# A change to a kernel

A Trainium2 kernel in Tile. Each change is traced through the code before it is run; then its result is given, and at the end why.

## The inputs

From the reference program:

~~~python
D_MODEL = 1024
BATCH = 1
SEQ = 256
DEPTH = 2
N_MIXERS = 3
D_PLE = 256
NORM_EPS = 1e-6
Q_BLOCK = 128
NEG_INF = -1e30
MLA_HEADS = 16
MLA_Q_RANK = 384
MLA_KV_RANK = 256
MLA_NOPE = 64
MLA_ROPE = 32
MLA_V = 64
ROPE_THETA = 10000.0
DIL_PATTERNS = ((128, 1), (512, 4), (2048, 16))
DIL_GROUPS = len(DIL_PATTERNS)
DIL_HEADS = 16
DIL_HEAD_DIM = 64
REL_BUCKETS = 32
REL_MAX_DIST = 2048
FOX_HEADS = 16
FOX_HEAD_DIM = 64
D_FF = -(-8 * D_MODEL // (3 * 256)) * 256
kernel_name = 'hybrid_mla_dilated_fox_trunk'
_drawn_inputs = setup_inputs
def setup_inputs(seed: int = 0) -> dict:
    key = jax.random.key(seed)
    ks = jax.random.split(key, 20)
    f32 = jnp.float32
    n_a, n_b, n_c = (len(range(m, DEPTH, N_MIXERS)) for m in range(N_MIXERS))
    def dense(k, shape):
        return jax.random.normal(k, shape, f32) * shape[-2] ** -0.5
    def gain(k, shape):
        return 1.0 + 0.1 * jax.random.normal(k, shape, f32)
    x = jax.random.normal(ks[0], (BATCH, SEQ, D_MODEL), f32)
    p = jax.random.normal(ks[1], (DEPTH, BATCH, SEQ, D_PLE), f32)
    offsets = jax.random.randint(ks[2], (BATCH, 1), 0, 4096, jnp.int32)
    positions = (offsets + jnp.arange(SEQ, dtype=jnp.int32)[None, :]).astype(jnp.int32)
    norm_g = gain(ks[3], (DEPTH, 4, D_MODEL))
    ffn_w_in = dense(ks[4], (DEPTH, D_MODEL, 2 * D_FF))
    ffn_w_out = dense(ks[5], (DEPTH, D_FF, D_MODEL))
    ple_w_proj = dense(ks[6], (DEPTH, D_PLE, D_MODEL))
    ple_w_gate = dense(ks[7], (DEPTH, D_MODEL, D_MODEL))
    rel_bias = 0.5 * jax.random.normal(ks[8], (REL_BUCKETS, DIL_GROUPS * DIL_HEADS), f32)
    mla_w_a = dense(ks[9], (n_a, D_MODEL, MLA_Q_RANK + MLA_KV_RANK + MLA_ROPE))
    mla_q_norm = gain(ks[10], (n_a, MLA_Q_RANK))
    mla_kv_norm = gain(ks[11], (n_a, MLA_KV_RANK))
    mla_w_uq = dense(ks[12], (n_a, MLA_Q_RANK, MLA_HEADS * (MLA_NOPE + MLA_ROPE)))
    mla_w_ukv = dense(ks[13], (n_a, MLA_KV_RANK, MLA_HEADS * (MLA_NOPE + MLA_V)))
    mla_w_o = dense(ks[14], (n_a, MLA_HEADS * MLA_V, D_MODEL))
    dil_w_qkv = dense(ks[15], (n_b, D_MODEL, DIL_GROUPS * 3 * DIL_HEADS * DIL_HEAD_DIM))
    dil_w_o = dense(ks[16], (n_b, DIL_HEADS * DIL_HEAD_DIM, D_MODEL))
    fox_w_qkvf = dense(ks[17], (n_c, D_MODEL, 3 * FOX_HEADS * FOX_HEAD_DIM + FOX_HEADS))
    fox_b_f = jax.random.uniform(ks[18], (n_c, FOX_HEADS), f32, 1.0, 5.0)
    fox_w_o = dense(ks[19], (n_c, FOX_HEADS * FOX_HEAD_DIM, D_MODEL))
    return {'x': x, 'p': p, 'positions': positions, 'norm_g': norm_g,
            'ffn_w_in': ffn_w_in, 'ffn_w_out': ffn_w_out,
            'ple_w_proj': ple_w_proj, 'ple_w_gate': ple_w_gate, 'rel_bias': rel_bias,
            'mla_w_a': mla_w_a, 'mla_q_norm': mla_q_norm, 'mla_kv_norm': mla_kv_norm,
            'mla_w_uq': mla_w_uq, 'mla_w_ukv': mla_w_ukv, 'mla_w_o': mla_w_o,
            'dil_w_qkv': dil_w_qkv, 'dil_w_o': dil_w_o,
            'fox_w_qkvf': fox_w_qkvf, 'fox_b_f': fox_b_f, 'fox_w_o': fox_w_o}
def setup_inputs(seed=0):
    import zlib
    import numpy as np
    out = dict(_drawn_inputs(seed))
    spreads = {}
    factors = {}
    for name, (base, spread) in spreads.items():
        noise = np.random.default_rng([zlib.crc32(name.encode()), seed]).standard_normal(out[name].shape)
        drawn = base * np.exp(spread * noise) if base else spread * noise
        out[name] = jnp.asarray(drawn.astype(out[name].dtype))
    for name, factor in factors.items():
        out[name] = (out[name] * factor).astype(out[name].dtype)
    return out
~~~

## The kernel

This version passes the check below. Parts that the changes do not touch are left out, as marked.

~~~python
import math
from contextlib import ExitStack
import numpy as np
import concourse.bass as bass
import concourse.tile as tile
from concourse import mybir
from concourse._compat import with_exitstack
F32 = mybir.dt.float32
F32R = mybir.dt.float32r
I32 = mybir.dt.int32
AF = mybir.ActivationFunctionType
ALU = mybir.AluOpType
T = 256
D = 1024
KT = 8
FF = 2816
NF = FF // 128
HEADS = 16
EPS = 1e-6
NEG = -1e30
NG = 3
DIL = (1, 4, 16)
SPAN = (128, 128, 128)
INV = [1.0, 0.5623413324356079, 0.3162277638912201, 0.17782793939113617, 0.10000000149011612,
# ... lines 25 to 42 stand in the diff
def weight_plan(a):
    def tiles(w):
        k, n = w.shape
        return w.reshape(k // 128, 128, n).transpose(1, 0, 2)
# ... lines 47 to 50 left out
    out = []
    def square(tag, w):
# ... lines 53 to 59 stand in the diff
    def ffn(i):
        win = tiles(a["ffn_w_in"][i])
# ... lines 62 to 64 left out
        first = np.concatenate([*gu(0), *gu(1)], axis=2)
# ... lines 66 to 79 left out
    first = np.concatenate([wa[:, :, 384:640], rope, rope, rope, rope], axis=2)
# ... lines 81 to 104 left out
    for j in range(HEADS // 2):
        if j == 0:
            first = np.concatenate([qk(0, 0, 0), qk(0, 1, 0), qk(1, 0, 0), qk(1, 1, 0)], axis=2)
# ... lines 108 to 116 left out
    ple(1, 0)
    ffn(1)
    return out
def plan_units(widths):
# ... lines 121 to 138 stand in the diff
        for u, (i, n, w, off) in enumerate(self.units):
            c = 0
            for k in range(n):
                self.unit_of[i + k] = (u, c)
                c += widths[i + k]
        self.raw = {}
        self.loaded = 0
# ... lines 146 to 152 stand in the diff
            return
        u = self.loaded
        i, n, w, off = self.units[u]
        t = self.pool.tile([128, 2048], F32, tag="raw", bufs=self.NRAW, name=f"raw{u}")
        src = bass.AP(tensor=self.dram.tensor, offset=self.dram.offset + off, ap=[[w, 128], [1, w]])
        self.nc.sync.dma_start(t[:, :w], src)
        self.raw[u] = t
        self.loaded += 1
    def prep(self):
        i = self.prepped
        u, c = self.unit_of[i]
        while self.loaded <= u:
            self.load()
        w = self.widths[i]
# ... lines 167 to 178 stand in the diff
            self.prep()
    def next(self, tag, ahead=None, keep=False):
        i = self.cur
        assert self.tags[i] == tag, (i, self.tags[i], tag)
        if not keep:
            self.live = i
        self.top_up(self.ahead if ahead is None else ahead)
        self.cur += 1
        return self.tiles.pop(i)
class Bank:
    def __init__(self, t):
        self.t = t
        self.fresh = True
    def first(self):
# ... lines 193 to 232 stand in the diff
    flip = cst[:, C_J:C_J + 128]
# ... lines 234 to 252 stand in the diff
            self.acc = sb("acc", [128, T], bufs=2)
        def add(self, src, eng):
            if self.n == 0:
                A.activation(self.acc, src, AF.Square)
            else:
                s = sb("sq", [128, T], bufs=3)
                A.activation(s, src, AF.Square)
                if self.n == 1:
                    V.scalar_tensor_tensor(self.acc, self.acc, D * EPS / 128, s, op0=ALU.add, op1=ALU.add)
                else:
                    eng.tensor_tensor(self.acc, self.acc, s, op=ALU.add)
            self.n += 1
    def colsum(b, acc, c0=0):
        for t in range(2):
            mm(b, b.t[:, c0 + t:c0 + t + 1], acc[:, t * 128:(t + 1) * 128], ones)
    def powcol(src, tag="rcol"):
        r = sb(tag, [128, 2], bufs=2)
        V.tensor_copy(r, src)
        G.tensor_tensor(r, r, mhalf, op=ALU.pow)
        return r
    def bcast(b, r, idm, c0=256):
# ... lines 274 to 313 stand in the diff
            for o in range(2):
                for k in range(2):
                    c = k * 512 + (2 * q + o) * 128
                    mm3(b, b.t[:, o * T:(o + 1) * T], ch[0][:, c:c + 128], ch[1][:, c:c + 128],
# ... lines 318 to 335 stand in the diff
            ch = ws.next("wa_ko", ahead=3)
        for o in range(3):
# ... lines 338 to 360 stand in the diff
            A.activation(x_[0][:, tl + k], src, AF.Copy, scale=cst[:, gcol + k:gcol + k + 1])
            V.scalar_tensor_tensor(x_[1][:, tl + k], src, cst[:, gcol + k:gcol + k + 1],
                                   x_[0][:, tl + k].bitcast(F32), op0=ALU.mult, op1=ALU.subtract)
# ... lines 364 to 366 left out
            else:
                A.activation(s, src, AF.Square)
                V.tensor_add(acc_, acc_, s)
    ckv = (sb("ckvh", [128, 2, T], F32R, pool=mp), sb("ckvl", [128, 2, T], F32R, pool=mp))
    cq = (sb("cqh", [128, 3, T], F32R, pool=mp), sb("cql", [128, 3, T], F32R, pool=mp))
    acckv = sb("acckv", [128, T], pool=mp)
# ... lines 373 to 388 stand in the diff
    colsum(bs2, acckv)
    pw2 = sb("pw2", [128, 2])
    V.tensor_mul(pw2, pw, pw)
    def second(s2, n):
        v = sb("v2", [128, 2], bufs=2)
        V.scalar_tensor_tensor(v, s2, 1024.0 / n, pw2, op0=ALU.mult, op1=ALU.mult)
        V.tensor_scalar(v, v, EPS, None, op0=ALU.add)
        r = powcol(v, "r2")
        V.scalar_tensor_tensor(r, r, 32.0, pw, op0=ALU.mult, op1=ALU.mult)
        return r
    rkv = second(bs2.t[:, 0:2], 256)
# ... lines 400 to 423 stand in the diff
        for o in range(4):
            if o % 2 == 0:
                bu.append(bank())
            for k in range(2):
                w0 = k * 512 + o * 128
                mm3(bu[-1], bu[-1].t[:, (o % 2) * T:(o % 2 + 1) * T], ch[0][:, w0:w0 + 128],
                    ch[1][:, w0:w0 + 128], ckv[0][:, k], ckv[1][:, k])
            if o == 0 and c == 0:
                V.tensor_copy(rbkv, bcast(bs2, rkv, ident))
            if o == 1 and c == 0:
# ... lines 434 to 446 stand in the diff
            b = bank()
            for k in range(2):
                sl = slice(t * 128, (t + 1) * 128)
# ... lines 450 to 459 stand in the diff
        a2 = sb("u2", [128, T], pool=mp, bufs=2)
        V.tensor_mul(a1, qr, cos)
        V.tensor_mul(a2, b.t[:, T:], sin)
        for s in range(4):
            G.tensor_tensor(q96[64:96, 4 * c + s, :], a1[s * 32:(s + 1) * 32], a2[s * 32:(s + 1) * 32], op=ALU.add)
    for c in range(4):
        if c % 2 == 0:
            ch = ws.next("uqr")
# ... lines 468 to 474 left out
        if len(rots) > 1:
            pc, pqr, pb = rots.pop(0)
            mm(pb, pb.t[:, T:], rotm, pqr)
            rope_finish(pc, pqr, pb)
    uqc = [None]
    def uq_nope(j):
# ... lines 481 to 517 stand in the diff
        pt = sb("mpt", [128, 384], bufs=2, pool=mp)
        A.activation(pt, b.t[:, :384], AF.Copy)
        mPT[hd] = pt
    ot = new_x()
    def m_av(hd):
# ... lines 523 to 526 left out
        pt = mPT.pop(hd)
# ... lines 528 to 535 left out
    for st_ in range(HEADS + 3):
        if st_ < HEADS:
            m_score(st_)
            if st_ % 2 == 0 and st_ // 2 + 1 < HEADS // 2:
                uq_nope(st_ // 2 + 1)
        if 0 <= st_ - 2 < HEADS:
# ... lines 542 to 555 stand in the diff
        pf = sb("pf", [128, 2, T], pool=fp)
        nc.gpsimd.dma_start(pf, pT[i])
        px = (sb("ph", [128, 2, T], F32R, pool=fp), sb("pl", [128, 2, T], F32R, pool=fp))
# ... lines 559 to 568 stand in the diff
            if k % 2 == 0:
                ch = ws.next("w_in_ko")
            for f in range(2):
                for o in range(2):
                    c = (k % 2) * 512 + (2 * f + o) * 128
# ... lines 574 to 582 stand in the diff
                gb[f] = bank()
            c = ws.next("w_u" if o else "w_g")
            for k in range(KT):
                mm3(gb[f], gb[f].t[:, o * T:(o + 1) * T], c[0][:, k * 128:(k + 1) * 128],
                    c[1][:, k * 128:(k + 1) * 128], x[0][:, k], x[1][:, k])
        def act(f):
# ... lines 589 to 595 left out
            uh = sb("uh", [128, T], F32R, bufs=5, pool=fp)
            ul = sb("ul", [128, T], F32R, bufs=5, pool=fp)
            A.activation(uh, sg, AF.Copy)
# ... lines 599 to 606 stand in the diff
        half(2, 1)
        V.tensor_copy(rbs, bcast(bst, r, ident32))
        for f in range(3):
            act(f)
        for f in range(3, NF):
            half(f, 0)
            half(f, 1)
            if f - 3 < NF - 4:
# ... lines 615 to 617 left out
                u.pop(f - 3)
            act(f)
        last = []
# ... lines 621 to 646 stand in the diff
        if k == 0:
            x1[0] = new_x()
            x1[1] = Acc()
# ... lines 650 to 674 stand in the diff
                                       ap=[[1, 128], [384, 6], [1, T]]))
        return t
    biases = {0: load_bias(0), 1: load_bias(1)}
    x, acc = x1
# ... lines 679 to 681 left out
    def qk_evac(j, g, b):
        V.tensor_mul(dQK[j][:, g, 0].rearrange("p (t i) -> p t i", t=2)[:, :, ::-1],
                     b.t[:, :T].rearrange("p (t i) -> p t i", t=2), rbd.rearrange("p (t i) -> p t i", t=2))
        V.tensor_mul(dQK[j][:, g, 1], b.t[:, T:], rbd)
# ... lines 686 to 702 left out
    def d_score(j, s):
        r = slice(s * 64, (s + 1) * 64)
        b0 = bank("A")
        b1 = psum.tile([128, 4, T], F32, tag="B2", bufs=1, name=nm("ds"))
        for g in range(NG):
            q, k = dQK[j][r, g, 0, :], dQK[j][r, g, 1, :]
            mm(b0, b0.t[:, g * 128:(g + 1) * 128], q[:, 0:128], k[:, 0:128])
            PE.matmul(b1[:, g, :], q[:, 128:256], k, start=g != 1, stop=True, skip_group_check=True)
        p = sb("dpr", [128, 1152], pool=dp, bufs=2)
# ... lines 712 to 718 stand in the diff
                               op0=ALU.add, op1=ALU.min, accum_out=st[:, 0:1])
        V.tensor_tensor_reduce(out=f1, in0=b1[:, 0:3, :].rearrange("p g k -> p (g k)"),
                               in1=bt[:, 3 * s:3 * s + 3, :].rearrange("p g k -> p (g k)"),
                               scale=-DIL_SCALE, scalar=3e38, op0=ALU.add, op1=ALU.min, accum_out=st[:, 1:2])
        A.activation(f0, f0, AF.Exp, bias=st[:, 0:1], scale=-1.0, accum_out=st[:, 2:3])
        A.activation(f1, f1, AF.Exp, bias=st[:, 1:2], scale=-1.0, accum_out=st[:, 3:4])
# ... lines 725 to 728 left out
        if s == 1 and j + 2 < HEADS // 2:
            biases[j + 2] = load_bias(j + 2)
    def d_trans(j, s):
# ... lines 732 to 738 stand in the diff
                             p[:, 384 + g * T + c * 128:384 + g * T + (c + 1) * 128], flip)
            if g == 1:
                V.tensor_copy(pt[:, g], b.t[:, 0:384])
            else:
                A.activation(pt[:, g], b.t[:, 0:384], AF.Copy)
        dPT[j, s] = pt
    def d_av(j, s, ot):
        if s == 0:
            dO[j] = psum.tile([128, 512], F32, tag="C", bufs=1, name=nm("do"))
        o = dO[j][s * 64:(s + 1) * 64, :T]
        pt = dPT.pop((j, s))
        for g in range(NG):
            c = slice(g * 128 + s * 64, g * 128 + (s + 1) * 64)
            PE.matmul(o, dV[j][:, 0, c], pt[:, g, 0:256], start=g == 0, stop=False, skip_group_check=True)
            PE.matmul(o[:, 128:256], dV[j][:, 1, c], pt[:, g, 256:384], start=False, stop=g == NG - 1,
                      skip_group_check=True)
# ... lines 755 to 775 stand in the diff
                    ch = ws.next("qk_ko")
# ... lines 777 to 784 left out
            qk_tile(b2_, 1)
            V.tensor_copy(rbd, bcast(bst, r, ident32))
            ot = new_x()
            for g, b in enumerate((b0, b1, b2_)):
# ... lines 789 to 830 stand in the diff
    large = 16 + (np.log(n / 16) / math.log(2048 / 16) * 16).astype(np.int64)
    return np.where(dist < 16, dist, np.minimum(large, 31))
def shape_constants():
    c = np.zeros((128, C_G), np.float32)
    p = np.arange(128)
    c[:, C_ID:C_ID + 128] = np.eye(128)
    c[:, C_ID32:C_ID32 + 128] = 32.0 * np.eye(128)
    m = np.arange(128)
    low = m % 32 < 16
    c[(m + 16)[low], C_ROT + m[low]] = -1.0
    c[(m - 16)[~low], C_ROT + m[~low]] = 1.0
    c[:, C_MASK + 128:C_MASK + 256] = np.where(p[None, :] <= p[:, None], 0.0, NEG)
    c[:, C_INV] = np.asarray(INV, np.float32)[p % 16]
    c[:, C_HPI] = math.pi / 2
# ... lines 845 to 859 stand in the diff
    a = {k: np.asarray(v) for k, v in inputs.items()}
    plan = weight_plan(a)
    tags = [t for t, _ in plan]
    widths = [w.shape[1] for _, w in plan]
    units, total = plan_units(widths)
    wts = np.empty(total, np.float32)
    for i, n, w, off in units:
        v = wts[off:off + 128 * w].reshape(128, w)
        c = 0
# ... lines 869 to 887 stand in the diff
           for n, v in arrays.items()]
    out = nc.dram_tensor("out_0", (D, T), F32, kind="ExternalOutput").ap()
    with tile.TileContext(nc) as tc:
# ... lines 891 to 893 left out
~~~

## The check

Each version is built for the chip and then run in the instruction-level simulator with its race detector on. The run must end, and the outputs must be finite and agree with the reference within bounds. A version can fail by a data race, a semaphore race, a deadlock, NaN or inf, wrong values, a read of memory that it has not written, or a refusal by the build. The simulator fills memory that was never written with NaN and refuses most reads of bytes that still belong to an earlier tile. Tile gives a tile its slot at its first write; tiles of one tag take their slots in the order in which the code first writes them, while other ready work may be reordered; a deadlock over slots is found when the kernel is built.

## Change 1, to the kernel above

~~~diff
--- before.py
+++ after.py
@@ -25,18 +25,19 @@
        0.05623413249850273, 0.03162277489900589, 0.017782794311642647, 0.009999999776482582,
        0.005623413249850273, 0.003162277629598975, 0.0017782794311642647, 0.0010000000474974513,
        0.000562341301701963, 0.0003162277571391314, 0.00017782794020604342]
+INNER = {"w_o": (4, 6, 5, 7), "gate": (4, 5, 6, 7)}
 MLA_SCALE = 96 ** -0.5
 DIL_SCALE = 64 ** -0.5
 C_ID = 0
 C_ID32 = 128
 C_ROT = 256
 C_MASK = 384
-C_INV = 640
-C_HPI = 641
-C_ONE = 642
-C_MH = 643
-C_J = 645
-C_G = C_J + 128
+C_J = 640
+C_INV = C_J + 128
+C_HPI = C_INV + 1
+C_ONE = C_HPI + 1
+C_MH = C_ONE + 1
+C_G = C_MH + 2
 C_QN = C_G + 64
 C_KVN = C_QN + 3
 C_N = C_KVN + 2
@@ -53,7 +54,7 @@
         t = tiles(w)
         for c in range(4):
             out.append((tag + "_ko", flat(t[:, 2 * c:2 * c + 2, :512])))
-        for o in range(4, 8):
+        for o in INNER[tag]:
             out.append((tag + "_ki", flat(t[:, :, o * 128:(o + 1) * 128])))
     def ple(i, o0):
         out.append(("proj", flat(tiles(a["ple_w_proj"][i])[:, :, o0 * 128:(o0 + 4) * 128])))
@@ -121,18 +122,23 @@
     units, i, off = [], 0, 0
     while i < len(widths):
         n, w = 1, widths[i]
-        while i + n < len(widths) and w + widths[i + n] <= 2048:
+        while i >= 4 and i + n < len(widths) and w + widths[i + n] <= 2048:
             w += widths[i + n]
             n += 1
         units.append((i, n, w, off))
         off += 128 * w
         i += n
     return units, off
+def order(tc, later, earlier):
+    tc.add_manual_dep(later.ins, earlier.ins.name,
+                      mybir.DependencyInfo(mybir.DependencyClass.NoSync, mybir.DependencyReason.DATA),
+                      reason="order")
 class Stream:
     NRAW = 3
     NHL = 7
-    def __init__(self, nc, pool, dram, tags, widths):
-        self.nc, self.pool, self.dram = nc, pool, dram
+    def __init__(self, tc, pool, dram, tags, widths):
+        self.tc, self.nc, self.pool, self.dram = tc, tc.nc, pool, dram
+        self.behind = {}
         self.tags, self.widths = tags, widths
         self.units, _ = plan_units(widths)
         self.unit_of = {}
@@ -146,7 +152,7 @@
         self.prepped = 0
         self.cur = 0
         self.live = 0
-        self.ahead = 5
+        self.ahead = 1
         self.tiles = {}
     def load(self):
         if self.loaded == len(self.units):
@@ -167,12 +173,19 @@
         src = self.raw[u][:, c:c + w]
         h = self.pool.tile([128, 1024], F32R, tag="wh", bufs=self.NHL, name=f"wh{i}")
         l = self.pool.tile([128, 1024], F32R, tag="wl", bufs=self.NHL, name=f"wl{i}")
-        self.nc.scalar.activation(h[:, :w], src, AF.Copy)
-        self.nc.vector.tensor_sub(l[:, :w], src, h[:, :w].bitcast(F32))
+        a = self.nc.scalar.activation(h[:, :w], src, AF.Copy)
+        v = self.nc.vector.tensor_sub(l[:, :w], src, h[:, :w].bitcast(F32))
+        if i in self.behind:
+            ea, ev = self.behind.pop(i)
+            order(self.tc, a, ea)
+            order(self.tc, v, ev)
         self.tiles[i] = (h, l)
         self.prepped += 1
         if i + 1 < len(self.widths) and self.unit_of[i + 1][0] != u:
             self.load()
+    def hold(self, i, act, vec):
+        assert i >= self.prepped, (i, self.prepped)
+        self.behind[i] = (act, vec)
     def top_up(self, ahead):
         n = len(self.widths)
         while self.prepped < min(n, self.live + self.NHL, self.cur + 1 + ahead):
@@ -193,40 +206,89 @@
         f, self.fresh = self.fresh, False
         return f
 @with_exitstack
-def trunk(ctx: ExitStack, tc: tile.TileContext, tags, widths, wts, xT, pT, positions, consts,
-          rel, onehot, rmask, out):
+def trunk(ctx: ExitStack, tc: tile.TileContext, tags, widths, wts, xT, x2, pT, positions, consts,
+          rel, onehot, out):
     nc = tc.nc
     main = ctx.enter_context(tc.tile_pool(name="main", bufs=1))
     psum = ctx.enter_context(tc.tile_pool(name="psum", bufs=1, space=bass.MemoryType.PSUM))
     dpool = ctx.enter_context(tc.tile_pool(name="dscr", bufs=1, space=bass.MemoryType.DRAM))
-    ctx.enter_context(tc.manual_schedule())
     uid = [0]
     def nm(s):
         uid[0] += 1
         return f"{s}_{uid[0]}"
     def sb(tag, shape, dt=F32, bufs=1, pool=None):
         return (pool or main).tile(shape, dt, tag=tag, bufs=bufs, name=nm(tag))
-    def bank(tag="in"):
-        return Bank(psum.tile([128, 512], F32, tag=tag, bufs=4 if tag == "in" else 1, name=nm("ps" + tag)))
+    turn = [0]
+    def bank(tag=None):
+        if tag is None:
+            turn[0] ^= 1
+            tag = ("in", "pt")[turn[0]]
+        return Bank(psum.tile([128, 512], F32, tag=tag, bufs=1 if tag in "AC" else 2, name=nm("ps" + tag)))
     V, A, G, PE = nc.vector, nc.scalar, nc.gpsimd, nc.tensor
-    ws = Stream(nc, main, wts, tags, widths)
+    ws = Stream(tc, main, wts, tags, widths)
     def mm(b, o, lhsT, rhs, stop=True):
         PE.matmul(o, lhsT, rhs, start=b.first(), stop=stop, skip_group_check=True)
     def mm3(b, o, wh, wl, xh, xl):
         mm(b, o, wh, xh, False)
         mm(b, o, wh, xl, False)
         mm(b, o, wl, xh, True)
+    mla = ExitStack()
+    mp = mla.enter_context(tc.tile_pool(name="mla", bufs=1))
     cst = sb("cst", [128, C_N])
     h = sb("h", [128, KT, T])
-    nc.scalar.dma_start(cst, consts)
-    for c in range(4):
-        nc.scalar.dma_start(h[:, 2 * c:2 * c + 2, :],
-                            bass.AP(tensor=xT.tensor, offset=xT.offset + c * 2 * T, ap=[[KT * T, 128], [1, 2 * T]]))
+    dma = nc.sync.dma_start
+    def load_x(k, n):
+        dma(h[:, k:k + n, :], bass.AP(tensor=xT.tensor, offset=xT.offset + k * T, ap=[[KT * T, 128], [1, n * T]]))
+    def gain(i, n, k):
+        c = C_G + (i * 4 + n) * 8 + k
+        return cst[:, c:c + 1]
+    def new_x():
+        return sb("xh", [128, KT, T], F32R, bufs=2), sb("xl", [128, KT, T], F32R, bufs=2)
+    def split(k, x, g):
+        if g is None:
+            a = A.activation(x[0][:, k], h[:, k], AF.Copy)
+            v = V.tensor_sub(x[1][:, k], h[:, k], x[0][:, k].bitcast(F32))
+        else:
+            a = A.activation(x[0][:, k], h[:, k], AF.Copy, scale=g)
+            v = V.scalar_tensor_tensor(x[1][:, k], h[:, k], g, x[0][:, k].bitcast(F32),
+                                       op0=ALU.mult, op1=ALU.subtract)
+        return a, v
+    posi = sb("posi", [128, T], I32, pool=mp)
+    dma(cst[:, C_INV:], consts[:, C_INV:])
+    dma(posi, bass.AP(tensor=positions.tensor, offset=positions.offset, ap=[[0, 128], [1, T]]))
+    load_x(0, 2)
     ws.load()
-    mla = ExitStack()
-    mp = mla.enter_context(tc.tile_pool(name="mla", bufs=1))
-    posi = sb("posi", [128, T], I32, pool=mp)
-    nc.gpsimd.dma_start(posi, bass.AP(tensor=positions.tensor, offset=positions.offset, ap=[[0, 128], [1, T]]))
+    load_x(2, 2)
+    ws.load()
+    load_x(4, 4)
+    ws.load()
+    oh = sb("q96", [128, HEADS * T], pool=mp)
+    rl = sb("rl", [33, NG * HEADS], pool=mp)
+    xt = sb("yg", [128, KT, T], pool=mp).rearrange("p a b -> p (a b)").rearrange("p (t n) -> p t n", t=2)
+    nc.gpsimd.memset(rl[32:33, :], 1.0)
+    cos = sb("cos", [128, T], pool=mp)
+    sin = sb("sin", [128, T], pool=mp)
+    ang = sb("ang", [128, T], pool=mp)
+    kf = sb("kf", [128, T], pool=mp)
+    V.tensor_copy(ang, posi)
+    V.tensor_scalar(ang, ang, cst[:, C_INV:C_INV + 1], None, op0=ALU.mult)
+    V.tensor_scalar(kf, ang, 1.0 / (2 * math.pi), 12582912.0, op0=ALU.mult, op1=ALU.add)
+    V.tensor_scalar(kf, kf, -12582912.0, None, op0=ALU.add)
+    V.scalar_tensor_tensor(ang, kf, -6.25, ang, op0=ALU.mult, op1=ALU.add)
+    V.scalar_tensor_tensor(ang, kf, -17.0 / 512, ang, op0=ALU.mult, op1=ALU.add)
+    V.scalar_tensor_tensor(ang, kf, -(2 * math.pi - 6.25 - 17.0 / 512), ang, op0=ALU.mult, op1=ALU.add)
+    V.scalar_tensor_tensor(kf, ang, -1.0, ang, op0=ALU.mult, op1=ALU.max)
+    A.activation(sin, ang, AF.Sin, scale=0.5)
+    A.activation(cos, kf, AF.Sin, scale=-0.5, bias=cst[:, C_HPI:C_HPI + 1])
+    x = new_x()
+    for k in range(KT):
+        split(k, x, gain(0, 0, k))
+        if k in (1, 3):
+            ws.prep()
+    dma(cst[:, :C_INV], consts[:, :C_INV])
+    dma(xt, x2)
+    dma(oh[0:33, 0:NG * 384], onehot)
+    dma(rl[0:32, :], rel)
     ident = cst[:, C_ID:C_ID + 128]
     ident32 = cst[:, C_ID32:C_ID32 + 128]
     rotm = cst[:, C_ROT:C_ROT + 128]
@@ -234,19 +296,8 @@
     mask = cst[:, C_MASK:C_MASK + T]
     ones = cst[:, C_ONE:C_ONE + 1]
     mhalf = cst[:, C_MH:C_MH + 2]
-    def gain(i, n, k):
-        c = C_G + (i * 4 + n) * 8 + k
-        return cst[:, c:c + 1]
-    def new_x():
-        return sb("xh", [128, KT, T], F32R, bufs=2), sb("xl", [128, KT, T], F32R, bufs=2)
-    def split(k, x, g):
-        if g is None:
-            A.activation(x[0][:, k], h[:, k], AF.Copy)
-            V.tensor_sub(x[1][:, k], h[:, k], x[0][:, k].bitcast(F32))
-        else:
-            A.activation(x[0][:, k], h[:, k], AF.Copy, scale=g)
-            V.scalar_tensor_tensor(x[1][:, k], h[:, k], g, x[0][:, k].bitcast(F32),
-                                   op0=ALU.mult, op1=ALU.subtract)
+    def table(func, src):
+        A.activation(sb("tbl", [128, 1], bufs=2), src, func)
     class Acc:
         def __init__(self):
             self.n = 0
@@ -274,40 +325,47 @@
         for t in range(2):
             mm(b, b.t[:, c0 + t * 128:c0 + (t + 1) * 128], r[:, t:t + 1].to_broadcast([128, 128]), idm)
         return b.t[:, c0:c0 + 256]
-    yg = None
-    px = None
-    def square_matmul(tag, x, evac, ko_done=0, ko_banks=None, chunk=None):
-        bs = ko_banks or [bank(), bank()]
-        for k in range(ko_done, KT):
+    px = fp = None
+    def square_matmul(tag, x, dst, evac):
+        for k in range(KT):
             if k % 2 == 0:
                 chunk = ws.next(tag + "_ko")
             for o in range(4):
                 c = (k % 2) * 512 + o * 128
-                mm3(bs[o // 2], bs[o // 2].t[:, (o % 2) * T:(o % 2 + 1) * T],
-                    chunk[0][:, c:c + 128], chunk[1][:, c:c + 128], x[0][:, k], x[1][:, k])
+                b, d = dst(o)
+                mm3(b, d, chunk[0][:, c:c + 128], chunk[1][:, c:c + 128], x[0][:, k], x[1][:, k])
         for o in range(4):
-            evac(o, bs[o // 2].t[:, (o % 2) * T:(o % 2 + 1) * T])
-        for o in range(4, KT):
-            b = bank()
+            evac(o, dst(o)[1])
+        for o in INNER[tag]:
+            b, d = dst(o)
             ch = ws.next(tag + "_ki")
             for k in range(KT):
-                mm3(b, b.t[:, :T], ch[0][:, k * 128:(k + 1) * 128], ch[1][:, k * 128:(k + 1) * 128],
-                    x[0][:, k], x[1][:, k])
-            evac(o, b.t[:, :T])
-    def post_norm(i, n, acc, proj, o0, x, g_next, sq_next):
+                mm3(b, d, ch[0][:, k * 128:(k + 1) * 128], ch[1][:, k * 128:(k + 1) * 128], x[0][:, k], x[1][:, k])
+            evac(o, d)
+    def post_norm(i, n, acc, dst, proj, o0, x, g_next, sq_next, freed):
+        ch = ws.next("proj", ahead=0)
         b = bank()
+        y0 = sb("y0", [128, 2, T], pool=fp)
+        for k in range(2):
+            A.activation(y0[:, k], dst(k)[1], AF.Copy, scale=gain(i, n, k))
         colsum(b, acc.acc)
         r = powcol(b.t[:, 0:2])
-        ple(i, proj, o0)
-        rb = bcast(b, r, ident32)
+        rbp = bcast(b, r, ident32)
+        rb = sb("rb", [128, T], pool=fp)
+        A.activation(rb, rbp, AF.Copy)
         for k in range(KT):
-            V.tensor_mul(yg[:, k], yg[:, k], rb)
-            V.tensor_add(h[:, k], h[:, k], yg[:, k])
-            split(k, x, g_next(k))
-            if sq_next is not None:
+            y = sb("y", [128, T], bufs=3, pool=fp)
+            if k < 2:
+                V.tensor_mul(y, y0[:, k], rbp)
+            else:
+                V.scalar_tensor_tensor(y, dst(k)[1], gain(i, n, k), rb, op0=ALU.mult, op1=ALU.mult)
+            V.tensor_add(h[:, k], h[:, k], y)
+            a, v = split(k, x, g_next(k))
+            if k % 2 and k // 2 < len(freed):
+                ws.hold(freed[k // 2], a, v)
+        if sq_next is not None:
+            for k in range(KT):
                 sq_next.add(h[:, k], G)
-    def ple(i, proj, o0):
-        ch = ws.next("proj", ahead=1)
         ph, pl = px
         for q in range(2):
             b = bank()
@@ -318,18 +376,16 @@
                         ph[:, k], pl[:, k])
             A.activation(proj[:, o0 + 2 * q:o0 + 2 * q + 2],
                          b.t.rearrange("p (o t) -> p o t", o=2), AF.Copy)
+    def wide_banks(first):
+        two = psum.tile([128, 2, 512], F32, tag="B2", bufs=1, name=nm("wide"))
+        a, c = bank("A"), bank("C")
+        bs = [a, c, Bank(two[:, 0, :]), Bank(two[:, 1, :])]
+        if first == "B":
+            bs = bs[2:] + bs[:2]
+        return lambda o: (bs[o // 2], bs[o // 2].t[:, (o % 2) * T:(o % 2 + 1) * T])
     def deferred_stat(b, acc):
         colsum(b, acc.acc)
         return powcol(b.t[:, 0:2], "rdef")
-    x = new_x()
-    acc = Acc()
-    for k in range(KT):
-        split(k, x, gain(0, 0, k))
-        if k == 1:
-            ws.top_up(1)
-    for k in range(KT):
-        acc.add(h[:, k], G)
-    ws.top_up(3)
     bkv, brp, bq, bst = bank(), bank(), bank(), bank("A")
     for k in range(KT):
         if k % 2 == 0:
@@ -338,23 +394,6 @@
             c = (k % 2) * 384 + o * 128
             b, d = (bkv, bkv.t[:, o * T:(o + 1) * T]) if o < 2 else (brp, brp.t[:, :T])
             mm3(b, d, ch[0][:, c:c + 128], ch[1][:, c:c + 128], x[0][:, k], x[1][:, k])
-    cos = sb("cos", [128, T], pool=mp)
-    sin = sb("sin", [128, T], pool=mp)
-    ang = sb("ang", [128, T], pool=mp)
-    kf = sb("kf", [128, T], pool=mp)
-    V.tensor_copy(ang, posi)
-    V.tensor_scalar(ang, ang, cst[:, C_INV:C_INV + 1], None, op0=ALU.mult)
-    V.tensor_scalar(kf, ang, 1.0 / (2 * math.pi), 12582912.0, op0=ALU.mult, op1=ALU.add)
-    V.tensor_scalar(kf, kf, -12582912.0, None, op0=ALU.add)
-    V.scalar_tensor_tensor(ang, kf, -6.25, ang, op0=ALU.mult, op1=ALU.add)
-    V.scalar_tensor_tensor(ang, kf, -17.0 / 512, ang, op0=ALU.mult, op1=ALU.add)
-    V.scalar_tensor_tensor(ang, kf, -(2 * math.pi - 6.25 - 17.0 / 512), ang, op0=ALU.mult, op1=ALU.add)
-    V.scalar_tensor_tensor(kf, ang, -1.0, ang, op0=ALU.mult, op1=ALU.max)
-    A.activation(sin, ang, AF.Sin, scale=0.5)
-    A.activation(cos, kf, AF.Sin, scale=-0.5, bias=cst[:, C_HPI:C_HPI + 1])
-    V.scalar_tensor_tensor(kf, sin, -2.0, sin, op0=ALU.mult, op1=ALU.mult)
-    V.scalar_tensor_tensor(sin, sin, 2.0, cos, op0=ALU.mult, op1=ALU.mult)
-    V.tensor_scalar(cos, kf, 1.0, None, op0=ALU.add)
     def low_rank(b, tl, n, x_, gcol, acc_):
         for k in range(n):
             src = b(k)
@@ -373,16 +412,25 @@
     accq = sb("accq", [128, T], pool=mp)
     krw = sb("krw", [128, T], pool=mp)
     low_rank(lambda k: bkv.t[:, k * T:(k + 1) * T], 0, 2, ckv, C_KVN, acckv)
-    A.activation(krw, brp.t[:, :T], AF.Copy)
+    pw = sb("pw", [128, 2], pool=mp)
+    for t in range(2):
+        A.activation(xt[:, t], xt[:, t], AF.Square, accum_out=pw[:, t:t + 1])
+    V.tensor_scalar(pw, pw, D * EPS, None, op0=ALU.add)
+    G.tensor_tensor(pw, pw, mhalf, op=ALU.pow)
+    V.scalar_tensor_tensor(kf, sin, -2.0, sin, op0=ALU.mult, op1=ALU.mult)
+    V.scalar_tensor_tensor(sin, sin, 2.0, cos, op0=ALU.mult, op1=ALU.mult)
+    V.tensor_scalar(cos, kf, 1.0, None, op0=ALU.add)
+    table(AF.Exp, cos[:, 0:1])
     def q_tile(o, b, d):
         c = ws.next("wa_q")
         for k in range(KT):
             mm3(b, d, c[0][:, k * 128:(k + 1) * 128], c[1][:, k * 128:(k + 1) * 128], x[0][:, k], x[1][:, k])
     q_tile(0, bq, bq.t[:, :T])
-    pw = deferred_stat(bst, acc)
     q_tile(1, bq, bq.t[:, T:])
     low_rank(lambda k: bq.t[:, k * T:(k + 1) * T], 0, 2, cq, C_QN, accq)
     rbp = bcast(bst, pw, ident32)
+    A.activation(krw, rbp, AF.Copy)
+    V.tensor_mul(krw, brp.t[:, :T], krw)
     krot = bank("C")
     mm(krot, krot.t[:, :T], rotm, krw)
     bs2 = bank()
@@ -400,24 +448,23 @@
     bq2 = bank()
     q_tile(2, bq2, bq2.t[:, :T])
     low_rank(lambda k: bq2.t[:, :T], 2, 1, cq, C_QN + 2, accq)
-    q96 = sb("q96", [96, HEADS, T], pool=mp)
-    k96 = sb("k96", [96, HEADS, T], pool=mp)
+    tb = sb("xh", [128, KT, T], bufs=2).rearrange("p a b -> p (a b)")
+    scr = dpool.tile([HEADS, NG * 384], F32, name="scr")
+    for g in range(NG):
+        b = bank("C")
+        mm(b, b.t[0:HEADS, 0:384], rl[:, g * HEADS:(g + 1) * HEADS], oh[0:33, g * 384:(g + 1) * 384])
+        A.activation(tb[0:HEADS, g * 384:(g + 1) * 384], b.t[0:HEADS, 0:384], AF.Copy, scale=1.0 / DIL_SCALE)
+    nc.gpsimd.dma_start(scr, tb[0:HEADS, 0:NG * 384])
+    q96 = sb("q96", [128, HEADS * T], pool=mp).rearrange("p (h t) -> p h t", h=HEADS)[0:96]
+    k96 = sb("k96", [128, HEADS * T], pool=mp).rearrange("p (h t) -> p h t", h=HEADS)[0:96]
     u1 = sb("u1", [128, T], pool=mp, bufs=2)
     u2 = sb("u2", [128, T], pool=mp, bufs=2)
     R = slice(64, 96)
     V.tensor_mul(u1[R], krw[R], cos[R])
     V.tensor_mul(u2[R], krot.t[R, :T], sin[R])
-    V.tensor_add(u1[R], u1[R], u2[R])
-    V.tensor_mul(u1[R], u1[R], rbp[R])
-    for c in range(4):
-        d = k96[64:96, 4 * c:4 * c + 4, :]
-        s = u1[R][:, None, :].to_broadcast([32, 4, T])
-        if c % 2:
-            V.tensor_copy(d, s)
-        else:
-            A.activation(d, s, AF.Copy)
+    for c in range(HEADS):
+        G.tensor_tensor(k96[R, c, :], u1[R], u2[R], op=ALU.add)
     rbkv = sb("rbkv", [128, T], pool=mp)
-    rbq = sb("rbq", [128, T], pool=mp)
     bu = []
     for c in range(2):
         ch = ws.next("uk")
@@ -434,13 +481,17 @@
                 bs3 = bank("A")
                 colsum(bs3, accq)
                 rq = second(bs3.t[:, 0:2], 384)
+                rqs = sb("rqs", [128, 2], pool=mp)
+                rqn = sb("rqn", [128, 2], pool=mp)
+                V.tensor_scalar(rqs, rq, MLA_SCALE, None, op0=ALU.mult)
+                V.tensor_scalar(rqn, rq, -MLA_SCALE, None, op0=ALU.mult)
             if o % 2 == 1:
                 for s in range(2):
                     src = bu[-1].t[s * 64:(s + 1) * 64, :].rearrange("p (o t) -> p o t", o=2)
                     hd = 8 * c + 4 * (o // 2) + s
                     V.tensor_mul(k96[0:64, hd:hd + 3:2, :], src,
                                  rbkv[s * 64:(s + 1) * 64, None, :].to_broadcast([64, 2, T]))
-    vt = sb("yg", [128, KT, T]).rearrange("p a b -> p (a b)").rearrange("p (t n) -> p t n", t=2)
+    vt = sb("yg", [128, KT, T], pool=mp).rearrange("p a b -> p (a b)").rearrange("p (t n) -> p t n", t=2)
     for c in range(2):
         ch = ws.next("uv")
         for t in range(2):
@@ -450,10 +501,6 @@
                 w0 = slice(k * 512, (k + 1) * 512)
                 mm3(b, b.t, ckv[0][:, k, sl], ckv[1][:, k, sl], ch[0][:, w0], ch[1][:, w0])
             A.activation(vt[:, t, c * 512:(c + 1) * 512], b.t, AF.Copy, scale=rkv[:, t:t + 1])
-            if c == 0 and t == 0:
-                V.tensor_copy(rbq, bcast(bs3, rq, ident))
-                V.tensor_mul(cos, cos, rbq)
-                V.tensor_mul(sin, sin, rbq)
     rots = []
     def rope_finish(c, qr, b):
         a1 = sb("u1", [128, T], pool=mp, bufs=2)
@@ -481,37 +528,42 @@
         if j % 2 == 0:
             uqc[0] = ws.next("uqn")
         ch = uqc[0]
-        b = bank()
+        b = bank("in")
         for k in range(3):
             w0 = k * 256 + (j % 2) * 128
             mm3(b, b.t[:, :T], ch[0][:, w0:w0 + 128], ch[1][:, w0:w0 + 128], cq[0][:, k], cq[1][:, k])
         for s in range(2):
-            V.tensor_mul(q96[0:64, 2 * j + s, :], b.t[s * 64:(s + 1) * 64, :T], rbq[s * 64:(s + 1) * 64, :])
+            A.activation(q96[0:64, 2 * j + s, :], b.t[s * 64:(s + 1) * 64, :T], AF.Copy)
     uq_nope(0)
     pc, pqr, pb = rots.pop(0)
     mm(pb, pb.t[:, T:], rotm, pqr)
     rope_finish(pc, pqr, pb)
-    def softmax(p, parts, scale):
-        st = sb("st", [128, 6], bufs=4)
+    def softmax(p, parts):
+        st = sb("st", [128, 8], bufs=4)
         for n, (c, s, a) in enumerate(parts):
-            V.tensor_tensor_reduce(out=p[:, c], in0=s, in1=a, scale=-scale, scalar=3e38,
+            V.tensor_tensor_reduce(out=p[:, c], in0=s, in1=a, scale=-1.0, scalar=3e38,
                                    op0=ALU.add, op1=ALU.min, accum_out=st[:, n:n + 1])
+        V.tensor_mul(st[:, 6:8], st[:, 0:2], rqs)
         for n, (c, s, a) in enumerate(parts):
-            A.activation(p[:, c], p[:, c], AF.Exp, bias=st[:, n:n + 1], scale=-1.0, accum_out=st[:, 2 + n:3 + n])
+            A.activation(p[:, c], p[:, c], AF.Exp, bias=st[:, 6 + n:7 + n], scale=rqn[:, n:n + 1],
+                         accum_out=st[:, 2 + n:3 + n])
         V.reciprocal(st[:, 4:6], st[:, 2:4])
         for n, (c, s, a) in enumerate(parts):
             V.tensor_scalar(p[:, c], p[:, c], st[:, 4 + n:5 + n], None, op0=ALU.mult)
+        return st
     mP, mPT, mO = {}, {}, {}
     def m_score(hd):
         b = bank("A" if hd % 2 == 0 else "C")
         mm(b, b.t[:, 0:128], q96[:, hd, 0:128], k96[:, hd, 0:128])
         mm(b, b.t[:, 128:384], q96[:, hd, 128:256], k96[:, hd, :])
         p = sb("mp", [128, 384], bufs=4, pool=mp)
-        softmax(p, [(slice(0, 128), b.t[:, 0:128], mask[:, 128:256]),
-                    (slice(128, 384), b.t[:, 128:384], mask)], MLA_SCALE)
+        st = softmax(p, [(slice(0, 128), b.t[:, 0:128], mask[:, 128:256]),
+                         (slice(128, 384), b.t[:, 128:384], mask)])
+        if hd == HEADS - 1:
+            table(AF.Sigmoid, st[:, 2:3])
         mP[hd] = p
     def m_trans(hd):
-        b = bank()
+        b = bank("pt")
         p = mP.pop(hd)
         for c in range(3):
             PE.transpose(b.t[:, c * 128:(c + 1) * 128], p[:, c * 128:(c + 1) * 128], ident)
@@ -542,14 +594,8 @@
             m_trans(st_ - 2)
         if 0 <= st_ - 3 < HEADS:
             m_av(st_ - 3)
-    yg = sb("yg", [128, KT, T])
-    def y_evac(i, n, acc_):
-        def evac(o, src):
-            acc_.add(src, V if o > 4 else G)
-            A.activation(yg[:, o], src, AF.Copy, scale=gain(i, n, o))
-        return evac
-    def sublayers(i, ot, ko_done, ko_banks, chunk, dst):
-        nonlocal px
+    def sublayers(i, ot, first, done):
+        nonlocal px, fp
         ffn = ExitStack()
         fp = ffn.enter_context(tc.tile_pool(name=nm("ffn"), bufs=1))
         proj = sb("proj", [128, KT, T], pool=fp)
@@ -559,10 +605,12 @@
         A.activation(px[0], pf, AF.Copy)
         V.tensor_sub(px[1], pf, px[0].bitcast(F32))
         a1 = Acc()
-        square_matmul("w_o", ot, y_evac(i, 1, a1), ko_done, ko_banks, chunk)
+        dst = wide_banks(first)
+        square_matmul("w_o", ot, dst, lambda o, src: a1.add(src, G if a1.n < 6 else V))
         x = new_x()
         a2 = Acc()
-        post_norm(i, 1, a1, proj, 0, x, lambda k: gain(i, 2, k), a2)
+        post_norm(i, 1, a1, dst, proj, 0, x, lambda k: gain(i, 2, k), a2,
+                  [ws.cur - 1 + ws.NHL])
         gb = {}
         gb[0], gb[1] = bank(), bank()
         for k in range(KT):
@@ -574,9 +622,7 @@
                     mm3(gb[f], gb[f].t[:, o * T:(o + 1) * T], ch[0][:, c:c + 128], ch[1][:, c:c + 128],
                         x[0][:, k], x[1][:, k])
         rbs = sb("rbs", [128, T])
-        accs = [bank("A"), None, None, bank("C")]
-        b2 = psum.tile([128, 2, 512], F32, tag="B2", bufs=1, name=nm("wacc"))
-        accs[1], accs[2] = Bank(b2[:, 0, :]), Bank(b2[:, 1, :])
+        dst = wide_banks("AC")
         u = {}
         def half(f, o):
             if o == 0:
@@ -599,8 +645,7 @@
             V.tensor_sub(ul, sg, uh.bitcast(F32))
             u[f] = (uh, ul)
         def down(f, c, o):
-            mm3(accs[o // 2], accs[o // 2].t[:, (o % 2) * T:(o % 2 + 1) * T], c[0][:, o * 128:(o + 1) * 128],
-                c[1][:, o * 128:(o + 1) * 128], *u[f])
+            mm3(*dst(o), c[0][:, o * 128:(o + 1) * 128], c[1][:, o * 128:(o + 1) * 128], *u[f])
         half(2, 0)
         bst = bank()
         r = deferred_stat(bst, a2)
@@ -621,26 +666,34 @@
         for n in range(4):
             last.append(ws.next("w_out", keep=n > 0))
         a3 = Acc()
-        ev = y_evac(i, 3, a3)
         def early(o):
             for n in range(3):
                 down(NF - 4 + n, last[n], o)
-        for o in range(3):
-            early(o)
-        for o in range(KT):
+        order = (0, 2, 4, 6, 1, 3, 5, 7)
+        for n in range(3):
+            early(order[n])
+        for n, o in enumerate(order):
             down(NF - 1, last[3], o)
-            ev(o, accs[o // 2].t[:, (o % 2) * T:(o % 2 + 1) * T])
-            if o + 3 < KT:
-                early(o + 3)
+            a3.add(dst(o)[1], G if n < 6 else V)
+            if n + 3 < KT:
+                early(order[n + 3])
         x = new_x()
-        post_norm(i, 3, a3, proj, 4, x, lambda k: None, None)
+        post_norm(i, 3, a3, dst, proj, 4, x, lambda k: None, None,
+                  [ws.cur - 4 + ws.NHL + n for n in range(4)])
         def gate_evac(o, src):
             sg = sb("sg", [128, T], bufs=2, pool=fp)
             A.activation(sg, src, AF.Sigmoid)
             V.tensor_mul(sg, sg, proj[:, o])
             V.tensor_add(h[:, o], h[:, o], sg)
-            dst(o)
-        square_matmul("gate", x, gate_evac)
+            done(o)
+        gb = {}
+        def gate_bank(o):
+            q = o // 2 if o < 4 else o
+            if q not in gb:
+                gb[q] = bank()
+            c = o % 2 if o < 4 else 0
+            return gb[q], gb[q].t[:, c * T:(c + 1) * T]
+        square_matmul("gate", x, gate_bank, gate_evac)
         ffn.close()
     x1 = [None, None]
     def to_next(k):
@@ -650,25 +703,9 @@
         split(k, x1[0], gain(1, 0, k))
         x1[1].add(h[:, k], V if k > 5 else G)
     mla.close()
-    sublayers(0, ot, 0, None, None, to_next)
+    sublayers(0, ot, "A", to_next)
     dil = ExitStack()
     dp = dil.enter_context(tc.tile_pool(name="dil", bufs=1))
-    oh = sb("bias", [128, 6, T], pool=dp, bufs=2)
-    rm = sb("bias", [128, 6, T], pool=dp, bufs=2)
-    rl = sb("rl", [32, NG * HEADS], pool=dp)
-    tb = sb("rtab", [HEADS, NG * 384], pool=dp)
-    ohf = oh.rearrange("p a b -> p (a b)")
-    rmf = rm.rearrange("p a b -> p (a b)")
-    nc.gpsimd.dma_start(ohf[0:32, 0:NG * 384], onehot)
-    nc.gpsimd.dma_start(rmf[0:HEADS, 0:NG * 384], rmask)
-    nc.gpsimd.dma_start(rl, rel)
-    scr = dpool.tile([HEADS, NG * 384], F32, name="scr")
-    for g in range(NG):
-        b = bank()
-        mm(b, b.t[0:HEADS, 0:384], rl[:, g * HEADS:(g + 1) * HEADS], ohf[0:32, g * 384:(g + 1) * 384])
-        V.scalar_tensor_tensor(tb[:, g * 384:(g + 1) * 384], b.t[0:HEADS, 0:384], 1.0 / DIL_SCALE,
-                               rmf[0:HEADS, g * 384:(g + 1) * 384], op0=ALU.mult, op1=ALU.add)
-    nc.gpsimd.dma_start(scr, tb)
     def load_bias(j):
         t = sb("bias", [128, 6, T], pool=dp, bufs=2)
         nc.gpsimd.dma_start(t, bass.AP(tensor=scr.tensor, offset=scr.offset + 2 * j * NG * 384,
@@ -712,7 +749,7 @@
         bt = biases[j]
         f0 = p[:, 0:384]
         f1 = p[:, 384:1152]
-        st = sb("st", [128, 6], bufs=4)
+        st = sb("st", [128, 8], bufs=4)
         V.tensor_tensor_reduce(out=f0.rearrange("p (g k) -> p g k", g=NG),
                                in0=b0.t[:, 0:384].rearrange("p (g k) -> p g k", g=NG),
                                in1=bt[:, 3 * s:3 * s + 3, 128:256], scale=-DIL_SCALE, scalar=3e38,
@@ -732,7 +769,7 @@
         p = dP.pop((j, s))
         pt = sb("dpt", [128, NG, 384], pool=dp, bufs=2)
         for g in range(NG):
-            b = bank()
+            b = bank("pt")
             PE.transpose(b.t[:, 0:128], p[:, g * 128:(g + 1) * 128], flip)
             for c in range(2):
                 PE.transpose(b.t[:, (c + 1) * 128:(c + 2) * 128],
@@ -755,21 +792,18 @@
         if s:
             A.activation(ot[0][:, j], dO[j][:, :T], AF.Copy)
             V.tensor_sub(ot[1][:, j], dO[j][:, :T], ot[0][:, j].bitcast(F32))
+    def attention(j):
+        return [lambda: d_score(j, 0), lambda: d_score(j, 1), lambda: None, lambda: d_trans(j, 0),
+                lambda: (d_trans(j, 1), d_av(j, 0, ot)), lambda: d_av(j, 1, ot)]
     ot = None
     for j in range(HEADS // 2):
         dQK[j] = sb("dqk", [128, NG, 2, T], pool=dp, bufs=2)
-        steps = []
-        if j:
-            steps = [lambda p=j - 1: d_score(p, 0), lambda p=j - 1: d_score(p, 1), None,
-                     lambda p=j - 1: d_trans(p, 0),
-                     lambda p=j - 1: (d_trans(p, 1), d_av(p, 0, ot)), lambda p=j - 1: d_av(p, 1, ot)]
+        steps = attention(j - 1) if j else []
         def step():
             if steps:
-                s_ = steps.pop(0)
-                if s_:
-                    s_()
+                steps.pop(0)()
         if j == 0:
-            b0, b1, b2_, bst = bank(), bank(), bank("C"), bank("A")
+            b0, b1, b2_, bst = bank("in"), bank("in"), bank("C"), bank("A")
             bb = [b0, b1]
             for k in range(KT):
                 if k % 2 == 0:
@@ -789,42 +823,23 @@
                 qk_evac(0, g, b)
         else:
             for g in range(NG):
-                b = bank()
+                b = bank("in")
                 for o in range(2):
                     qk_tile(b, o)
                     if o == 1:
                         qk_evac(j, g, b)
                     step()
-        bs = [bank(), bank()]
+        bs = [bank("in"), bank("in")]
         for n in range(4):
             v_chunk(j, n, bs)
         while steps:
             step()
-    jl = HEADS // 2 - 1
-    bs = [bank(), bank()]
-    def wo_part(k, ch):
-        for o in range(4):
-            c = (k % 2) * 512 + o * 128
-            mm3(bs[o // 2], bs[o // 2].t[:, (o % 2) * T:(o % 2 + 1) * T],
-                ch[0][:, c:c + 128], ch[1][:, c:c + 128], ot[0][:, k], ot[1][:, k])
-    d_score(jl, 0)
-    for c in range(3):
-        ch = ws.next("w_o_ko")
-        wo_part(2 * c, ch)
-        if c == 0:
-            d_score(jl, 1)
-        elif c == 1:
-            d_trans(jl, 0)
-        wo_part(2 * c + 1, ch)
-    d_trans(jl, 1)
-    ch = ws.next("w_o_ko")
-    wo_part(6, ch)
-    d_av(jl, 0, ot)
-    d_av(jl, 1, ot)
+    for s_ in attention(HEADS // 2 - 1):
+        s_()
     dil.close()
     def store(k):
         nc.sync.dma_start(out[k * 128:(k + 1) * 128, :], h[:, k])
-    sublayers(1, ot, 7, bs, ch, store)
+    sublayers(1, ot, "B", store)
     assert ws.cur == len(widths)
 def t5_bucket(dist):
     n = np.maximum(dist.astype(np.float64), 1.0)
@@ -845,15 +860,15 @@
     c[:, C_J:C_J + 128] = np.eye(128)[::-1]
     c[:, C_ONE] = 1.0
     c[:, C_MH:C_MH + 2] = -0.5
-    onehot = np.zeros((32, NG, 384), np.float32)
-    rmask = np.full((HEADS, NG, 384), NEG / DIL_SCALE, np.float32)
+    onehot = np.zeros((33, NG, 384), np.float32)
+    onehot[32] = NEG
     rel = 255 - np.arange(384)
     for g, d in enumerate(DIL):
         ok = (rel >= 0) & (rel % d == 0) & (rel // d <= SPAN[g])
         b = t5_bucket(np.maximum(rel, 0))
         onehot[b[ok], g, np.nonzero(ok)[0]] = 1.0
-        rmask[:, g, ok] = 0.0
-    return c, onehot.reshape(32, -1), rmask.reshape(HEADS, -1)
+        onehot[32, g, ok] = 0.0
+    return c, onehot.reshape(33, -1)
 def kernel(**inputs):
     import concourse.bacc as bacc
     from concourse.bass_utils import run_bass_kernel_spmd
@@ -869,19 +884,19 @@
         for k in range(n):
             v[:, c:c + widths[i + k]] = plan[i + k][1]
             c += widths[i + k]
-    shp, onehot, rmask = shape_constants()
+    shp, onehot = shape_constants()
     consts = np.concatenate([
         shp, a["norm_g"].reshape(8, 8, 128).transpose(2, 0, 1).reshape(128, 64),
         a["mla_q_norm"][0].reshape(3, 128).T, a["mla_kv_norm"][0].reshape(2, 128).T], axis=1)
     arrays = {
         "wts": wts,
         "xT": np.ascontiguousarray(a["x"][0].T.reshape(KT, 128, T).transpose(1, 0, 2)).reshape(128, KT * T),
+        "x2": np.ascontiguousarray(a["x"][0].reshape(2, 128, D).transpose(1, 0, 2)),
         "pT": np.ascontiguousarray(a["p"][:, 0].transpose(0, 2, 1).reshape(2, 2, 128, T).transpose(0, 2, 1, 3)),
         "positions": np.ascontiguousarray(a["positions"].reshape(-1)),
         "consts": np.ascontiguousarray(consts),
         "rel": np.ascontiguousarray(a["rel_bias"]),
         "onehot": onehot,
-        "rmask": rmask,
     }
     nc = bacc.Bacc("TRN2", target_bir_lowering=False, num_devices=1)
     aps = [nc.dram_tensor("in_" + n, v.shape, mybir.dt.from_np(v.dtype), kind="ExternalInput").ap()
~~~

### Trace

1. Hunks in order.
 - Constants: `INNER` added; `C_J` moves to 640, the small columns follow.
 - `square` emits `_ki` chunks by `INNER[tag]`; `plan_units` keeps chunks 0 to 3 single.
 - `Stream`: `order`, `behind`, `hold`, `ahead` 5 to 1.
 - `trunk`: `manual_schedule` dropped; `bank()` alternates tags `in`/`pt`; startup DMAs move to sync; `oh` takes tag `q96`, `xt` takes `yg`, both in the mla pool.
 - `square_matmul`, `post_norm`, `wide_banks`: outputs stay in A, C, B2 until `post_norm`.
 - First norm comes from `x2` by accumulated squares; the bias table moves into the MLA phase (`tb` on tag `xh`).
 - MLA softmax takes the query norm per partition (`rqs`, `rqn`).
 - FFN and the dilated tail are reordered; `rmask` becomes row 32 of `onehot`.

2. Constants. C_J=640, C_INV=768, C_HPI=769, C_ONE=770, C_MH=771, C_G=773. `shape_constants` writes by name into width C_G and the gains are concatenated after. `dma(cst[:, C_INV:], ...)` and the later `dma(cst[:, :C_INV], ...)` cover all 842 columns; `ident` and `rotm` are first read after the second in code order.

3. PSUM total: `in` 2, `pt` 2, A 1, C 1, B2 two banks (4 x 256 x 4 bytes = 4 KiB). That is 8 of 8.

4. Early ring: `turn` goes to 1 first, so bkv=pt, brp=in, bq=pt, bs2=in, bq2=pt, the `bu` tiles in, pt, in, pt. bq2 needs bkv, last read by the first `low_rank`. `bu[0]` needs brp, last read by `V.tensor_mul(krw, brp.t[:, :T], krw)`. The third `bu` needs bs2, last read by the `rbkv` copy at c=0, o=0. None of those readers needs the waiting tile.

5. Does tag C deadlock? `krot = bank("C")` with one slot; the table loop asks for `bank("C")` three times before the code reaches `V.tensor_mul(u2[R], krot.t[R, :T], sin[R])`. In strict code order PE would wait for a slot whose last reader comes later. The u2 multiply needs krot, sin and a u2 slot, nothing from the table matmuls. It runs on Vector, krot is released, and the loop proceeds. C is first written in code order, and krot's last reader waits for none of the table matmuls, so no cycle forms.

6. Tag `xh` order: x, tb, ot, then the sublayer tiles. ot waits for x, whose last reads are the `q_tile` matmuls; the next waits for tb, last read by the scr DMA. Tag `q96`: oh is last read by table matmuls, which do not need q96. Tag `yg`: xt is consumed by the Square activations before vt.

7. Bias table contents. `rl[32:33]` is memset to 1, rows 0:32 come by DMA, oh rows 0:33 by DMA; the K=33 product therefore reads only written rows. Row 32 adds -1e30 where banned and 0 where allowed; scaling by 1/DIL_SCALE = 8 gives -8e30, the same as the old rmask value NEG/DIL_SCALE. `tb[0:16, 0:1152]` is wholly written before the DMA reads it. `load_bias` still goes through `scr.tensor`.

8. First norm. `x2` is [128, 2, 1024], token t*128+p, so `pw[:, t]` is the sum over D of squares, plus D*EPS. The old accumulator added D*EPS/128 on 128 partitions, the same sum. `bst` gets its first matmul in `bcast`, columns 256:512, with `first()` true, and only those columns are read. krw is multiplied by the broadcast before rotation; a column scale commutes with rotm.

9. Softmax. For dilated scores the bias is pre-divided by the scale, so the reduce multiplies the sum. With -1.0 it gives -(s+mask), and the minimum is -max. Bias `st*rqs` is -max·rq·scale; scale `rqn` times p is +rq·scale·s. The exponent is rq·scale·(s-max). Parts 0 and 1 hold queries 0–127 and 128–255, matching rq columns. cos and sin no longer carry rbq and q96 no longer takes it, so rq is applied once. Masked entries give a large negative finite exponent, hence 0.

10. Wide banks. dst(o) uses bs[o//2], half o%2. One `first()` per bank marks its first matmul; the second half's columns have clear bits and are overwritten, as the Trainium skill's PSUM page states for groups on disjoint columns. In w_o the order 4,6,5,7 opens column half 1 of bs[2] after half 0 ended; no second start clears it. The plan's order uses the same `INNER`.

11. `post_norm` operands: `scalar_tensor_tensor(y, dst(k)[1], gain, rb)` has one PSUM tensor, rb being SBUF; for k<2, y0 is SBUF and rbp PSUM. At most one PSUM input each, the limit the Trainium skill gives for Vector. GpSimd sees only acc/sq, u1, u2, r, pw, all SBUF. `fp` is set by `nonlocal px, fp` before use.

12. `hold`. First call: last w_o_ki is L, held index L+7; `proj` with ahead=0 leaves prepped at most L+3, so the assertion holds. Second: c is the next index, held c+3..c+6, prepped at most c+1. Post_norm needs chunk c only, so no edge points back. The edges join ACT to ACT and Vector to Vector, so NoSync suits them. Inside `sublayers` the local tuple `order` shadows the function only there; `Stream.prep` sees the global.

13. FFN ring: gb[0], gb[1], gb[2], bst are four consecutive alternating banks, exactly four slots; bst is read into rbs before `act(0)`. `wide_banks("AC")` waits for the first set, last read in `post_norm`, upstream of gate products. Gate makes q = 0,1,4,5,6,7 progressively, each evacuated before the ring returns to it.

14. Attention: qk and v banks take `in`, transposes `pt`, so neither waits for the other. The last head pair finishes before `sublayers(1, ot, "B")`, so all ot slices are written. Slots used by hidden `m_av` lines cannot be traced.

15. Space: during MLA, yg (8 KiB) only changes pool, rbq (1 KiB) goes, rl and small columns come: no growth. During FFN, y0, rb and y add 6 KiB against 8 KiB of yg gone.

16. Weighing: no certain fault was found. The riskiest new access is tag C's single slot with krot still unread; the Vector multiply into u2, independent of the table matmuls, closes it. A build-time slot deadlock is the main remaining possibility. The forecast is a pass.

Verdict before the run: it passes the check (chance of passing: 77 in 100).

### Result

The version passed the check.

## Why change 1 passed

A near version was refused by the build:

~~~text
AssertionError: tensor_tensor: in0 and in1 cannot both be in PSUM; an instruction reads at most one non-scalar input from PSUM (copy one to SBUF first)
  line 885, in kernel: trunk(tc, tags, widths, *aps, out)
  line 419, in trunk: V.tensor_mul(krw, brp.t[:, :T], rbp)
~~~

From that version to this one (the hunks that bear on the fault; 15 others are left out):

~~~diff
--- before.py
+++ after.py
@@ -341,10 +346,18 @@
         ch = ws.next("proj", ahead=0)
         b = bank()
+        y0 = sb("y0", [128, 2, T], pool=fp)
+        for k in range(2):
+            A.activation(y0[:, k], dst(k)[1], AF.Copy, scale=gain(i, n, k))
         colsum(b, acc.acc)
         r = powcol(b.t[:, 0:2])
-        rb = bcast(b, r, ident32)
+        rbp = bcast(b, r, ident32)
+        rb = sb("rb", [128, T], pool=fp)
+        A.activation(rb, rbp, AF.Copy)
         for k in range(KT):
-            y = sb("y", [128, T], bufs=3)
-            V.scalar_tensor_tensor(y, dst(k)[1], gain(i, n, k), rb, op0=ALU.mult, op1=ALU.mult)
+            y = sb("y", [128, T], bufs=3, pool=fp)
+            if k < 2:
+                V.tensor_mul(y, y0[:, k], rbp)
+            else:
+                V.scalar_tensor_tensor(y, dst(k)[1], gain(i, n, k), rb, op0=ALU.mult, op1=ALU.mult)
             V.tensor_add(h[:, k], h[:, k], y)
             a, v = split(k, x, g_next(k))
@@ -417,5 +430,6 @@
     low_rank(lambda k: bq.t[:, k * T:(k + 1) * T], 0, 2, cq, C_QN, accq)
     rbp = bcast(bst, pw, ident32)
-    V.tensor_mul(krw, brp.t[:, :T], rbp)
+    A.activation(krw, rbp, AF.Copy)
+    V.tensor_mul(krw, brp.t[:, :T], krw)
     krot = bank("C")
     mm(krot, krot.t[:, :T], rotm, krw)
~~~

The version passes because no Vector instruction on the printed lines takes two tensor inputs from PSUM. The place closest to breaking is the key rotary product. `brp.t` comes from `bank()`, and `rbp` is what `bcast` returns, a slice of `b.t` for `bst`, so both lie in PSUM.

Now `A.activation(krw, rbp, AF.Copy)` moves the broadcast into SBUF, and `V.tensor_mul(krw, brp.t[:, :T], krw)` has one PSUM input and an in-place SBUF one. The near version wrote `V.tensor_mul(krw, brp.t[:, :T], rbp)`, and the builder's message names exactly that line.

The rule comes from the message: an instruction reads at most one non-scalar input from PSUM. The Trainium skill's PSUM page agrees and adds that on the chip the second is read as zeros with no error.

The near version had the same shape again in `post_norm`: `dst(k)[1]` with `rb = bcast(b, r, ident32)`. The build stopped before it, so its refusal is likely but not run. Here `rb` is an SBUF copy for k from 2 to 7, and for k of 0 and 1 the SBUF tile `y0` meets `rbp`.

The trace in hindsight. The forecast was right. Step 11 decided it for `post_norm`, with the one-PSUM-input limit. The `krw` product, where the near version was refused, got only arithmetic in step 8; its operand memories were never tested, and step 16 named tag C as the riskiest place instead.
Step 11, "GpSimd sees only acc/sq, u1, u2, r, pw": it also touches `rl`, `mhalf`, `k96` and `q96`, all SBUF. Step 14, "qk and v banks take `in`": at j=0 the third qk bank is `bank("C")`.
Step 14 met the left-out `m_av` lines and said so. The pass settles step 16's doubt: the build finds no slot deadlock on tag C.

To carry over. When a change keeps matmul results in PSUM longer, or stops copying a broadcast out of it, list the memory of both tensor inputs of every Vector instruction that reads them, following helper return values such as `bcast` back to their bank.
